# A change to a kernel

A Trainium2 kernel in raw Bass. Each change is traced through the code before it is run; then its result is given, and at the end why.

## The inputs

From the reference program:

~~~python
D_MODEL = 2048
BATCH = 1
SEQ = 256
DEPTH = 2
EPS = 1e-6
NEG = -1e30
QB = 128
MLA_HEADS = 8
MLA_Q_RANK = 384
MLA_KV_RANK = 128
MLA_NOPE = 64
MLA_ROPE = 32
MLA_V = 64
MLA_QK = MLA_NOPE + MLA_ROPE
ROPE_THETA = 10000.0
DIL_HEADS = 12
DIL_HD = 64
DIL_W = DIL_HEADS * DIL_HD
DIL_PATTERNS = ((128, 1), (512, 4), (2048, 16))
N_BUCKETS = 32
BUCKET_MAX_DIST = 1024
ML_HEADS = 4
ML_HD = 192
ML_W = ML_HEADS * ML_HD
ML_CONV = 5
ML_CHUNK = 128
ML_F_BIAS_LO = 3.0
ML_F_BIAS_HI = 6.0
N_GROUPS = 4
EXPERTS_PER_GROUP = 4
N_EXPERTS = N_GROUPS * EXPERTS_PER_GROUP
MOE_TOPK = 2
D_EXPERT = 512
IN_SIZES = (MLA_Q_RANK, MLA_KV_RANK, MLA_ROPE, DIL_W, DIL_W, DIL_W, ML_W, ML_W, ML_W, 4 * ML_HEADS)
C_IN = sum(IN_SIZES)
D_MIX = MLA_HEADS * MLA_V + DIL_W + ML_W
kernel_name = 'hybrid_mla_dilated_mlstm_hmoe_encoder'
~~~

The reference program's inputs, by name, type and shape:

~~~text
x: float32 [1, 256, 2048]
positions: int32 [1, 256]
rel_bias: float32 [32, 12]
norm_mix: float32 [2, 2048]
w_in: float32 [2, 2048, 5168]
mla_norm_cq: float32 [2, 384]
mla_w_uq: float32 [2, 384, 768]
mla_norm_ckv: float32 [2, 128]
mla_w_ukv: float32 [2, 128, 1024]
mla_q_norm: float32 [2, 96]
mla_k_norm: float32 [2, 96]
dil_q_norm: float32 [2, 64]
dil_k_norm: float32 [2, 64]
ml_conv_w: float32 [2, 5, 768]
ml_conv_b: float32 [2, 768]
ml_w_q: float32 [2, 4, 192, 192]
ml_w_k: float32 [2, 4, 192, 192]
ml_gate_bias: float32 [2, 2, 2, 4]
ml_out_norm: float32 [2, 768]
w_out: float32 [2, 2048, 2048]
norm_ffn: float32 [2, 2048]
router_group_w: float32 [2, 2048, 4]
router_group_b: float32 [2, 4]
router_expert_w: float32 [2, 2048, 16]
router_expert_b: float32 [2, 16]
moe_w_gate: float32 [2, 16, 2048, 512]
moe_w_up: float32 [2, 16, 2048, 512]
moe_w_down: float32 [2, 16, 512, 2048]
~~~

## The kernel

This version passes the check below. Parts that the changes do not touch are left out, as marked.

~~~python
from contextlib import ExitStack
import numpy as np
import concourse.bass as bass
from concourse import mybir
F32 = mybir.dt.float32
I32 = mybir.dt.int32
ALU = mybir.AluOpType
ACT = mybir.ActivationFunctionType
AX = mybir.AxisListType.X
P = 128
S = 256
NT = S // P
D = 2048
KT = D // P
DEPTH = 2
# ... lines 16 to 25 left out
H_M, HD_M, TAPS = 4, 192, 5
# ... lines 27 to 31 left out
NE = NG * EPG
CAP = 64
NE_PAD = NE + 2
CAP_T = CAP // NT
# ... lines 36 to 50 left out
CH = 256
# ... lines 52 to 76 left out
H_TOP = HD_M - P
# ... lines 78 to 83 left out
K_ID, K_FLIP, K_MASK = 0, P, 2 * P
# ... lines 85 to 114 left out
class Uses:
    def __init__(self, n):
        self.n, self.at = n, {}
        self.count = {"pre": [0] * n, "layer": [0] * n}
        self.part = "pre"
    def once(self, name, r):
        c = self.count[self.part]
        self.at[name] = (self.part, r, c[r])
        c[r] += 1
    def where(self, name):
        return self.at[name][1]
    def before(self, name, l=0):
        part, r, k = self.at[name]
# ... lines 128 to 134 stand in the diff
N_BPAIR = N_OUT // 2
TOKENS_EARLY, TOKENS_LATE = (0, 1), (4, 5, 2, 6, 3, 7)
K_B = KT - K_A
HB = K_B // 2
HALF_B = HB * CH
N_APAIR = N_OUT // 2
# ... lines 141 to 146 stand in the diff
    homes = [{(k, p): p * KT + k for k in range(KT) for p in range(2)}]
    for q in range(1, N_QUAD):
        left = [[homes[-1][k, p] for k in range(KT)] for p in range(2)]
# ... lines 150 to 152 left out
def plan_banks():
# ... lines 154 to 167 left out
    for d in range(2):
        b.once(f"rows{d}", 6 + d)
# ... lines 170 to 207 left out
    for j, bank in zip(TOKENS_EARLY + TOKENS_LATE, (2, 3, 4, 2, 3, 4, 0, 1)):
# ... lines 209 to 212 left out
        b.once(f"gx{n}_0", 4 + n % 4)
    for i in range(NE // 2):
        b.once(f"g0_{i}", 0)
# ... lines 216 to 221 stand in the diff
                b.once(f"gx{n}_{quad}", 4 + n % 4)
        b.once(f"u1_{i}", 3)
# ... lines 224 to 234 stand in the diff
    b.once(f"dy4_{NE // 2 - 1}", 4)
    for k in range(KT // 2):
        b.once(f"sc{k}_{NE // 2 - 1}", LAST_BANKS[k])
# ... lines 238 to 243 left out
    if at in MLA_AT:
# ... lines 245 to 317 left out
def build(nc, a, consts, onehot, lncount, out):
    with ExitStack() as ctx:
# ... lines 320 to 324 left out
        X = sb("X", [P, KT, S])
# ... lines 326 to 328 left out
        K = sb("K", [P, N_CONST])
# ... lines 330 to 356 left out
        ps = ctx.enter_context(nc.psum_tensor("ps", [P, 8, 512], F32))
# ... lines 358 to 363 left out
        ident, flip = K[:, K_ID:K_ID + P], K[:, K_FLIP:K_FLIP + P]
# ... lines 365 to 371 left out
        xtok = prf[:, 0:NT * D].rearrange("p (t d) -> p t d", t=NT)
        at = KT * S
        tri = prf[:, at:at + P]
        Sw = prf[0:2 * CAP, at + 704:at + 704 + S]
# ... lines 376 to 379 left out
        Y = probf[0:2 * CAP, 0:D]
# ... lines 381 to 436 left out
        def parts_of(h):
            lo, hi = h * HD_M, (h + 1) * HD_M
# ... lines 439 to 451 left out
        halves_in = {f"{n}{j}": sem(f"halves_in_{n}{j}") for n in ("g0", "u0", "g1", "u1", "dn0", "dn1") for j in range(2)}
# ... lines 453 to 462 left out
        def after(name, l, j=0, i=None, stride=0):
# ... lines 464 to 475 left out
        def bank(name):
            return ps[:, BANKS.where(name), :]
        def ready(name, l=0):
            return psum_full[BANKS.where(name)], BANKS.before(name, l) + 1
        def freed(name, l=0):
            return psum_free[BANKS.where(name)], BANKS.before(name, l)
        def copied(name, l=0):
            return psum_free[BANKS.where(name)], BANKS.before(name, l) + 1
        def made(name):
            return psum_full[BANKS.where(name)], 1
        def read(name):
            return psum_free[BANKS.where(name)], 1
# ... lines 488 to 538 left out
        def _(sp):
            sp.dma_start(par[:, :, :], a["params"]).then_inc(par_in, 16)
            def load_x(q):
                sp.dma_start(X[:, 4 * q:4 * q + 4, :], a["x_t"][:, 4 * q:4 * q + 4, :]).then_inc(x_in[q], 16)
            def load(name, l, src, width=SLOT):
                due = empty(name, l)
                if due:
                    sp.wait_ge(*due)
                sp.dma_start(slot(name)[:, 0:width], src).then_inc(slot_full[SLOTS.where(name)], 16)
            def load_gate(j, l):
                load(f"g0{j}_0", l, a["moe_w_gate"][l, j, 0])
            for l in range(DEPTH):
                due, part = empty("c0", l), KT // 4 * LAT[0][1]
                if due:
                    sp.wait_ge(*due)
                for q in range(4):
                    if l == 0:
                        load_x(q)
                    sp.dma_start(slot("c0")[:, q * part:(q + 1) * part], a["w_lat0"][l][:, q * part:(q + 1) * part]).then_inc(
                        c0_in[q] if q < 3 else slot_full[SLOTS.where("c0")], 16)
                if l:
                    sp.wait_ge(*ready(f"sc0_{NE // 2 - 1}", l - 1))
# ... lines 561 to 570 left out
                for j in range(N_OUT):
                    if j == 5:
                        sp.wait_ge(*copied(f"do{H_D // 2 - 1}", l))
                        sp.dma_start(w_rt.rearrange("p k c -> p (k c)"), a["w_router"][l]).then_inc(rw_in, 16)
# ... lines 575 to 583 left out
                def load_piece(reader, q):
# ... lines 585 to 587 left out
                    sp.wait_ge(*(ready(f"{reader}_0", l) if last else after(f"{reader}_piece", l, q)))
                    for name, src in source.items():
                        if IN_PIECES[name] == reader:
                            sp.dma_start(slot(name)[:, q * n:(q + 1) * n], src[:, q * n:(q + 1) * n]).then_inc(
                                slot_full[SLOTS.where(name)] if last else pieces_in[name], 16)
                def load_halves(n, w):
                    for lo, hi in ((0, 2), (2, 3), (3, 4)) if n in ("u1", "dn1") else ((0, 2), (2, 4)):
                        for j in range(2):
                            name = f"{n}{j}_{NE // 2 - 1}"
                            if lo == 0:
                                sp.wait_ge(*empty(name, l))
                            part = slice(lo * (SLOT // 4), hi * (SLOT // 4))
                            sp.dma_start(slot(name)[:, part], w[j][:, part]).then_inc(
                                halves_in[f"{n}{j}"] if lo == 0 else slot_full[SLOTS.where(name)] if hi == 4 else third_in[f"{n}{j}"], 16)
                for i in range(NE // 2 - 1):
# ... lines 603 to 611 left out
                    if i == 0:
                        load(EARLY, l, gate[l, 1, 1])
                        for q in range(4):
                            load_piece("g0", q)
                            load_piece("u0", q)
# ... lines 617 to 620 left out
                for n, w, half in (("g0", gate, 0), ("u0", up, 0), ("g1", gate, 1), ("u1", up, 1), ("dn0", down, 0), ("dn1", down, 1)):
# ... lines 622 to 624 left out
                wait_alone(sp, *after("flags", l))
                runs, due = sweep_due(sp)
                with sp.If(due > 0):
                    with sp.Fori(0, NE) as e:
                        sp.wait_ge(sweep_dve, runs * SWEEP_DVE + 4 + e * 2)
                        for n, (w, half) in enumerate(SWEEP_BLOCKS):
                            sp.dma_start(ring[:, n, :], half_of(w, e, half)).then_inc(sweep_load, 16)
                    wait_alone(sp, sweep_dve, runs * SWEEP_DVE + SWEEP_DVE)
            for k in range(KT // 2):
                sp.wait_ge(*copied(f"sc{k}_{NE // 2 - 1}", DEPTH - 1))
                sp.dma_start(out[:, 2 * k:2 * k + 2, :], X[:, 2 * k:2 * k + 2, :]).then_inc(done, 16)
            sp.wait_ge(done, 16 * KT // 2)
        @block.gpsimd
        def _(pool):
            pool.wait_ge(x_in[3], 16)
            pool.dma_start(K[:, :], consts).then_inc(const_in, 16)
# ... lines 641 to 652 left out
            for l in range(DEPTH):
                if l:
                    for k in range(KT // 2):
                        pool.wait_ge(*copied(f"sc{k}_{NE // 2 - 1}", l - 1))
                    pool.dma_start(x_dram, X[:, :, :]).then_inc(x_out, 16)
# ... lines 658 to 676 left out
                pool.dma_start(X[:, :, :], x_dram if l else a["x_t"]).then_inc(x_back, 16)
# ... lines 678 to 680 left out
            pool.wait_ge(x_back, 16 * DEPTH)
            pool.wait_ge(bias_out, 32 + 16 * (DEPTH - 1))
        @block.tensor
        def _(pe):
            def mm(o, lhsT, rhs, start=True, stop=True):
                return pe.matmul(o, lhsT, rhs, start=start, stop=stop, skip_group_check=True)
# ... lines 687 to 691 left out
            def project(name, l, w, t):
                if t == 0:
                    pe.wait_ge(*freed(name, l))
# ... lines 695 to 697 left out
                if t == NT - 1:
                    last.then_inc(*made(name))
            def attention(kind, pairs, s, l):
                if s >= 3:
                    u = s - 3
                    name = f"{kind}o{u}"
                    pe.wait_ge(*freed(name, l))
# ... lines 705 to 711 left out
                    last.then_inc(*made(name))
                if 1 <= s <= pairs:
                    u = s - 1
                    for j in range(2):
                        pe.wait_ge(*freed(f"{kind}s{2 * u + j}", l))
                        pe.wait_ge(*copied(f"{kind}t{u}{j if kind == 'a' else 0}", l))
                    for t in range(NT):
                        for j in range(2):
                            qk = qkT[0:QK_A, u % 2, j, :] if kind == "a" else qkT[j * HD_D:(j + 1) * HD_D, u % 2, 0, :]
                            last = mm(bank(f"{kind}s{2 * u + j}")[:, t * S:(t + 1) * S], qk[:, t * P:(t + 1) * P], qk[:, S:2 * S])
                            if t == NT - 1:
                                last.then_inc(*made(f"{kind}s{2 * u + j}"))
                if 2 <= s <= pairs + 1:
                    u = s - 2
                    for j in range(2):
                        h = 2 * u + j
                        name = f"{kind}p{h}"
                        pe.wait_ge(*freed(name, l))
# ... lines 730 to 734 left out
                        last.then_inc(*made(name))
                if s < pairs and kind == "d":
                    pe.wait_ge(*freed(f"dt{s}0", l))
# ... lines 738 to 741 left out
                    last.then_inc(*made(f"dt{s}0"))
                if s < pairs and kind == "a":
                    for j in range(2):
                        name, h = f"at{s}{j}", 2 * s + j
                        pe.wait_ge(*freed(name, l))
# ... lines 747 to 750 left out
                        last.then_inc(*made(name))
            def project_u(m, l):
# ... lines 753 to 755 left out
                pe.wait_ge(*freed(name, l))
# ... lines 757 to 759 left out
                last.then_inc(*made(name))
            def queries_keys(g, l):
# ... lines 762 to 764 left out
                for i in "ab":
                    pe.wait_ge(*freed(f"mq{i}{g}", l))
# ... lines 767 to 769 left out
                for n in range(2):
# ... lines 771 to 775 left out
                    if n == 0:
                        pe.wait_ge(*freed(f"mqc{g}", l))
                    mm(o[1][top, :], w_qk[:, n, a, P:HD_M], uc[:, a, :], True, False)
                    mm(o[1][low, :], w_qk[:, n, c, 0:H_TOP], uc[:, c, :], True, False)
                    if n == 1:
                        last_a.then_inc(*made(f"mqa{g}"))
                        last_b.then_inc(*made(f"mqb{g}"))
                    mm(o[1][top, :], w_qk[top, n, b, P:HD_M], uc[top, b, :], False, True)
                    last = mm(o[1][low, :], w_qk[low, n, b, 0:H_TOP], uc[low, b, :], False, True)
                last.then_inc(*made(f"mqc{g}"))
            def scores(g, l):
                for c in "abc":
                    pe.wait_ge(*copied(f"mq{c}{g}", l))
                for j in range(2):
                    pe.wait_ge(*freed(f"ms{2 * g + j}", l))
                for s in range(NT):
# ... lines 792 to 794 left out
                    for j in range(2):
                        rows = slice(j * H_TOP, (j + 1) * H_TOP)
                        last = mm(o[j], mqk[rows, 1, 1, s * P:(s + 1) * P], mqk[rows, 0, 1, :], False, True)
                        if s == NT - 1:
                            last.then_inc(*made(f"ms{2 * g + j}"))
            def values(g, l):
                pe.wait_ge(*copied(f"ms{g}", l))
                for d in range(2):
                    name = f"n{g}{d}"
                    pe.wait_ge(*freed(name, l))
# ... lines 805 to 810 left out
                    last.then_inc(*made(name))
            def mixed(l):
                pe.wait_ge(*after("y_ml", l))
                for j in range(5, KT // 2):
                    name = f"y{j}"
                    pe.wait_ge(*freed(name, l))
# ... lines 817 to 821 left out
                    last.then_inc(*made(name))
            def product_a(name, u, l):
# ... lines 824 to 837 left out
                pe.wait_ge(*freed(name, l))
# ... lines 839 to 843 left out
                last.then_inc(*made(name))
            def product_out(name, u, l):
# ... lines 846 to 861 left out
                pe.wait_ge(*freed(name, l))
# ... lines 863 to 866 left out
                last.then_inc(*made(name))
            for l in range(DEPTH):
                pe.wait_ge(*freed("c0", l))
# ... lines 870 to 876 left out
                last.then_inc(*made("c0"))
                for j, n in ((1, LAT[1][1]), (2, LAT[2][1])):
                    pe.wait_ge(*loaded(f"c{j}", l))
                    for t in range(NT):
                        project(f"c{j}", l, slot(f"c{j}")[:, 0:KT * n].rearrange("p (k c) -> p k c", k=KT), t)
                        if j == 1 and t == 1:
                            pe.wait_ge(*freed("ssq", l))
# ... lines 884 to 887 left out
                            last.then_inc(*made("ssq"))
                if l == 0:
                    pe.wait_ge(bias_in, 48)
                    mm(bank("bias")[0:H_D, :], rb, oh).then_inc(*made("bias"))
# ... lines 892 to 895 left out
                for t in range(NT):
                    pe.wait_ge(*freed(f"lat{t}", l))
                    for k in range(4):
                        last = pe.transpose(bank(f"lat{t}")[:, k * P:(k + 1) * P], PR[:, t, k * P:(k + 1) * P], ident)
                    last.then_inc(*made(f"lat{t}"))
# ... lines 901 to 903 left out
                for t in range(NT):
                    for j in range(4):
                        name = f"up{t}{j}"
                        pe.wait_ge(*freed(name, l))
# ... lines 908 to 914 left out
                        last.then_inc(*made(name))
# ... lines 916 to 918 left out
                for d in range(2):
                    pe.wait_ge(*freed(f"rows{d}", l))
# ... lines 921 to 924 left out
                    last.then_inc(*made(f"rows{d}"))
# ... lines 926 to 929 left out
                def product(name, u):
# ... lines 931 to 944 left out
                    pe.wait_ge(*freed(name, l))
                    for k in range(HK):
                        last = mm(bank(name)[:, half * CH:(half + 1) * CH], lhs[:, k, :], rhs[:, k, :], first and k == 0, k == HK - 1)
                    last.then_inc(*made(name))
                def step(at):
                    if at == 3:
                        pe.wait_ge(*freed("gcols", l))
# ... lines 952 to 957 left out
                        last.then_inc(*made("gcols"))
# ... lines 959 to 1003 left out
                def by_token(j):
                    t, g = j // (KT // 4), j % (KT // 4)
                    pe.wait_ge(*freed(f"xt{j}", l))
                    for q in range(4):
                        last = pe.transpose(bank(f"xt{j}")[:, q * P:(q + 1) * P], X[:, 4 * g + q, t * P:(t + 1) * P], ident)
                    last.then_inc(*made(f"xt{j}"))
                def route(j):
                    pe.wait_ge(*copied(f"b{('c21', 'c12')[j % 2]}_{j // 2}", l))
                    if j == 0:
                        pe.wait_ge(*after("w_rg", l))
                        pe.wait_ge(*freed("route", l))
# ... lines 1015 to 1018 left out
                    if j == N_OUT - 1:
                        last.then_inc(*made("route"))
# ... lines 1021 to 1032 left out
                pe.wait_ge(*freed("ss2", l))
# ... lines 1034 to 1040 left out
                last.then_inc(*made("ss2"))
                pe.wait_ge(*freed("lg", l))
# ... lines 1043 to 1045 left out
                last.then_inc(*made("lg"))
# ... lines 1047 to 1050 left out
                for name, w in (("rank", tri), ("count", ones[:, :])):
                    pe.wait_ge(*freed(name, l))
                    for t in range(NT):
                        last = mm(bank(name)[:, t * NE:(t + 1) * NE], w, picked[:, t, 0:NE])
                    last.then_inc(*made(name))
                by_token(TOKENS_LATE[-1])
                def gather(quad, ns):
                    for n in ns:
                        name = f"gx{n}_{quad}"
                        pe.wait_ge(*freed(name, l))
# ... lines 1061 to 1068 left out
                        last.then_inc(*made(name))
# ... lines 1070 to 1076 left out
                def expert(n, i, quarters=range(4)):
                    name = f"{n}_{i}"
                    w = [slot(f"{n}{j}_{i}").rearrange("p (k c) -> p k c", k=KT) for j in range(2)]
                    if 0 in quarters:
                        for j in range(2):
                            block_in(f"{n}{j}_{i}")
                        pe.wait_ge(*freed(name, l))
                    for q in quarters:
                        if i == NE // 2 - 1 and q == 2 and n == "u1":
                            for j in range(2):
                                pe.wait_ge(third_in[f"{n}{j}"], 16 * (l + 1))
                        elif i == NE // 2 - 1 and q == (3 if n == "u1" else 2):
                            for j in range(2):
                                pe.wait_ge(*loaded(f"{n}{j}_{i}", l))
                        for k in range(4 * q, 4 * q + 4):
                            if n == "g0" and i % 2 == 0 and k % 2 == 0:
                                pe.wait_ge(*copied(f"gx{k // 2}_{i // 2}", l))
                            for j in range(2):
                                own_rows = slice(j * CAP, (j + 1) * CAP)
                                last = mm(bank(name)[own_rows, 0:CH], xg(k, i)[:, own_rows], w[j][:, k, :], k == 0, k == KT - 1)
                        if q == 3:
                            last.then_inc(*made(name))
                        elif i == 0 and (q + 1) % (4 // PIECES[n]) == 0:
                            last.then_inc(*signal(f"{n}_piece"))
                def turn_h(half, i):
                    name = f"ht{half}_{i}"
                    pe.wait_ge(*copied(f"u{half}_{i}", l))
                    pe.wait_ge(*freed(name, l))
                    for q in range(2):
                        last = pe.transpose(bank(name)[:, q * 2 * CAP:(q + 1) * 2 * CAP], gated[:, (2 * half + q) * P:(2 * half + q + 1) * P], ident)
# ... lines 1107 to 1122 stand in the diff
                    for t in range(NT):
                        last = pe.transpose(bank(f"sw_{i}")[0:2 * CAP, t * P:(t + 1) * P], Gw[:, t, :], ident)
                    last.then_inc(*made(f"sw_{i}"))
                def written(i):
                    pe.wait_ge(*copied(f"sw_{i}", l))
                    for n in range(4):
                        pe.wait_ge(*copied(f"dy{n}_{i}", l))
                gather(0, (0, 1, 2))
                for q in range(4):
                    expert("g0", 0, (q,))
                    expert("u0", 0, (q,))
                    gather(0, range(2 * q + 3, min(2 * q + 5, PARTS)))
                for i in range(NE // 2):
# ... lines 1136 to 1159 stand in the diff
                        gather(gathered_in(i), range(PARTS // 2))
# ... lines 1161 to 1175 stand in the diff
                    def down(name, half, lo, hi):
                        w = [slot(f"dn{half}{j}_{i}").rearrange("p (n k c) -> p n k c", n=4, k=4) for j in range(2)]
                        pe.wait_ge(*freed(name, l))
                        for k in range(4):
                            if k == 2 and (half, lo) == (0, 0):
                                pe.wait_ge(*copied(f"ht1_{i}", l))
                            for j in range(2):
                                own_rows = slice(j * CAP, (j + 1) * CAP)
                                last = mm(bank(name)[own_rows, 0:(hi - lo) * CH], hs[:, k, own_rows], w[j][:, lo:hi, k, :], k == 0, k == 3)
                        last.then_inc(*made(name))
# ... lines 1186 to 1188 left out
                    if i == NE // 2 - 1:
# ... lines 1190 to 1196 left out
                        scatter(i, (0, 1))
# ... lines 1198 to 1217 left out
                with nc.body(f"sweep_{l}", valid_engines=[mybir.EngineType.PE]):
# ... lines 1219 to 1230 left out
                    for k in range(KT):
                        for t in range(NT):
                            last = mm(ps[:, k // 2, k % 2 * S + t * P:k % 2 * S + (t + 1) * P], xtok[:, t, k * P:(k + 1) * P], diag[:, t, :])
                    last.then_inc(sweep_pe, 1)
                    wait_alone(pe, sweep_dve, runs * SWEEP_DVE + 4)
                    with pe.Fori(0, NE) as e:
                        pe.wait_ge(sweep_load, runs * (NE * 96) + 96 + e * 96)
                        pe.wait_ge(sweep_dve, runs * SWEEP_DVE + 4 + e * 2)
                        for n in range(4):
                            w = ring[:, n, :].rearrange("p (k c) -> p k c", k=KT)
                            for q in range(2):
                                for k in range(KT):
                                    last = mm(ps[:, n, q * S:(q + 1) * S], w[:, k, q * P:(q + 1) * P], XN[:, k, :], k == 0, k == KT - 1)
                        last.then_inc(sweep_pe, 1)
                        pe.wait_ge(sweep_dve, runs * SWEEP_DVE + 5 + e * 2)
                        for half in range(2):
                            w = ring[:, 4 + half, :].rearrange("p (n k c) -> p n k c", n=4, k=4)
                            for q in range(KT // 2):
                                o = ps[:, (4 + q // 2) if half == 0 else q // 2, q % 2 * S:(q % 2 + 1) * S]
                                for k in range(4):
                                    last = mm(o, w[:, q // 2, k, q % 2 * P:(q % 2 + 1) * P], hT[:, k, :], k == 0, k == 3)
                            last.then_inc(sweep_pe, 1)
                    wait_alone(pe, sweep_dve, runs * SWEEP_DVE + SWEEP_DVE)
                    pe.br(f"all_placed_{l}")
                nc.switch_bb(f"all_placed_{l}")
                for n in (3, 4):
                    pe.wait_ge(*copied(f"dy{n}_{NE // 2 - 1}", l))
                    scatter(NE // 2 - 1, (n + 3,))
        def pcol(l, r):
            return par[:, l, r:r + 1]
        def pcol96(l, r):
            return par96[:, l, r:r + 1]
        def t_h(ap, h):
            return ap.rearrange("p t (h w) -> p t h w", h=h)
# ... lines 1265 to 1272 left out
        def cells(u):
# ... lines 1274 to 1278 left out
            edges = sorted({0, CH} | {lo for lo, _, _ in one + two})
            found = []
            for lo, hi in zip(edges, edges[1:]):
                at = [next(c + lo - first for first, c, n in part if first <= lo < first + n) for part in (one, two)]
                found.append((lo, hi - lo, at[0], at[1]))
# ... lines 1284 to 1291 left out
        def _(dve):
# ... lines 1293 to 1321 left out
            def gained(k, l):
                dve.tensor_scalar(XN[:, k, :], X[:, k, :], pcol(l, R_MIX + k), None, ALU.mult).then_inc(*signal("xg_even"))
# ... lines 1324 to 1339 left out
            def convolve(j, l):
                s = j - TAPS // 2
                lo, hi = max(0, -s), S - max(0, s)
# ... lines 1343 to 1400 left out
            for l in range(DEPTH):
# ... lines 1402 to 1539 left out
                def evict(name, u):
# ... lines 1541 to 1548 left out
                    for lo, n, ca, cb in cells(u):
                        to, plus = {"p6": ((0, cb), (1, ca)), "w": ((1, cb), (1, ca)), "p5": ((1, cb), (1, cb)),
# ... lines 1551 to 1856 left out
                def tokens_of_quad(quad):
                    for t in range(NT):
                        for j in range(QUAD):
                            ins = one_hot(Gm[:, t, j * CAP_T:(j + 1) * CAP_T], t, QUAD * quad + j, seen)
                        ins.then_inc(*signal("gm"))
                def add_moe(i, ks):
                    for k in ks:
                        name = f"sc{k}_{i}"
                        dve.wait_ge(*ready(name, l))
                        x = X[:, 2 * k:2 * k + 2, :].rearrange("p k s -> p (k s)")
                        if i == 0:
                            dve.tensor_copy(x, bank(name)).then_inc(*read(name))
                        else:
                            dve.tensor_tensor(x, x, bank(name), ALU.add).then_inc(*read(name))
                own.wait()
                tokens_of_quad(0)
                dve.wait_ge(*ready("count", l))
                dve.tensor_reduce(rs1[:, 4, 0:1], bank("count")[:, 0:NT * NE], AX, ALU.max).then_inc(*read("count"))
                dve.wait_ge(*copied("count", l))
                do(dve.tensor_tensor(fl[:, 1:2], fl[:, 1:2], fl[:, 0:1], ALU.add))
                do(dve.tensor_scalar(fl[:, 0:1], rs1[:, 4, 0:1], float(CAP_T), None, ALU.is_gt))
# ... lines 1878 to 1897 left out
                def slots_kept(i):
                    dve.wait_ge(*ready(f"sw_{i}", l))
                    dve.tensor_copy(Sw, bank(f"sw_{i}")[0:2 * CAP, 0:S]).then_inc(*read(f"sw_{i}"))
# ... lines 1901 to 1903 left out
                own.wait()
                for i in range(NE // 2):
# ... lines 1906 to 1912 stand in the diff
                        dve.tensor_tensor(gated[:, half * CH:(half + 1) * CH], sgs[:, half * CH:(half + 1) * CH],
                                          bank(f"u{half}_{i}")[0:2 * CAP, 0:CH], ALU.mult).then_inc(*read(f"u{half}_{i}"))
                        if half == 0:
                            if i % 2 == 0 and i // 2 + 1 < N_QUAD:
# ... lines 1917 to 1941 stand in the diff
                    for t in range(NT):
                        ins = dve.tensor_scalar(diag[:, t, :], ident, rstd2[:, t:t + 1], None, ALU.mult)
# ... lines 1944 to 1954 left out
                    with dve.Fori(0, NE) as e:
# ... lines 1956 to 1963 left out
                        for k in range(KT // 2):
                            dve.wait_ge(sweep_pe, runs * SWEEP_PE + (5 + k // 4) + e * 3)
                            x = X[:, 2 * k:2 * k + 2, :].rearrange("p k s -> p (k s)")
                            ins = dve.tensor_tensor(x, x, ps[:, (4 + k) % 8, :], ALU.add)
                        ins.then_inc(sweep_dve, 1)
                    wait_alone(dve, sweep_dve, runs * SWEEP_DVE + SWEEP_DVE)
                for k in range(KT // 2):
                    if l + 1 < DEPTH:
                        dve.wait_ge(*copied(f"sc{k}_{NE // 2 - 1}", l))
                        gained(2 * k, l + 1)
                    if k in (2, 4):
                        add_moe(NE // 2 - 1, (5 + k // 2,))
        @block.scalar
        def _(act):
# ... lines 1978 to 1981 left out
            def gained(k, l):
                act.activation(XN[:, k, :], X[:, k, :], ACT.Copy, scale=pcol(l, R_MIX + k)).then_inc(*signal("xg_odd"))
            act.wait_ge(ones_set, 2)
            own.did(act.activation(scr[:, 2048:2049], ones[:, 0:1], ACT.Copy))
# ... lines 1986 to 1990 left out
            def keep(name, l, lo, w):
                act.wait_ge(*ready(name, l))
                for t in range(NT):
                    ins = act.activation(PR[:, t, lo:lo + w], bank(name)[:, t * CH:t * CH + w], ACT.Copy, scale=rstd_x[:, t:t + 1])
                ins.then_inc(*read(name))
            for l in range(DEPTH):
                def attention(kind, pairs, cols, s):
                    if s >= 3:
# ... lines 1999 to 2001 left out
                        if kind == "a":
                            act.activation(y_t(u), src, ACT.Copy).then_inc(*read(f"ao{u}"))
                        else:
                            act.activation(y_t(4 + u), src.rearrange("p (t n) -> p t n", t=NT), ACT.Copy).then_inc(*read(f"do{u}"))
# ... lines 2006 to 2032 left out
                for q in range(4):
                    act.activation(SQ[:, 4 * q:4 * q + 4, :].rearrange("p k s -> p (k s)"),
                                   X[:, 4 * q:4 * q + 4, :].rearrange("p k s -> p (k s)"), ACT.Square).then_inc(*signal("sq"))
# ... lines 2036 to 2053 left out
                for t in range(NT):
                    for j in range(2):
                        name = f"up{t}{j}"
                        act.wait_ge(*ready(name, l))
                        act.activation(q_mla[:, t, j * 384:(j + 1) * 384], bank(name)[:, 0:384], ACT.Copy).then_inc(*read(name))
# ... lines 2059 to 2068 left out
                for d in range(2):
                    act.wait_ge(*ready(f"rows{d}", l))
# ... lines 2071 to 2116 left out
                for j in range(2 * N_PAIR, N_SEQ):
                    for t in range(NT):
                        if t == NT - 1:
                            act.wait_ge(*ready(f"m{j}", l))
                            c = MO + (j - (N_SEQ - 3)) * CH
                            act.activation(PR[:, :, c:c + CH], bank(f"m{j}").rearrange("p (t c) -> p t c", t=NT), ACT.Copy).then_inc(*read(f"m{j}"))
# ... lines 2123 to 2128 left out
                def queries(g):
# ... lines 2130 to 2132 left out
                    for c, i in (("a", 0), ("c", 1)):
                        act.wait_ge(*ready(f"mq{c}{g}", l))
                        act.activation(mqk[:, 0, i, :], bank(f"mq{c}{g}")[:, 0:S], ACT.Copy)
                        act.activation(mqk[:, 1, i, :], bank(f"mq{c}{g}")[:, S:2 * S], ACT.Copy, scale=HD_M ** -0.5).then_inc(*read(f"mq{c}{g}"))
# ... lines 2137 to 2181 left out
                def by_token(j):
                    act.wait_ge(*ready(f"xt{j}", l))
                    act.activation(xtok[:, j // (KT // 4), j % (KT // 4) * 512:(j % (KT // 4) + 1) * 512], bank(f"xt{j}"), ACT.Copy).then_inc(*read(f"xt{j}"))
                for n in range(N_OUT):
# ... lines 2186 to 2189 left out
                    act.activation(sq_x[:, n % 2, :], X[:, 2 * j:2 * j + 2, :].rearrange("p k s -> p (k s)"), ACT.Square).then_inc(*signal("sq2"))
# ... lines 2191 to 2203 left out
                def gathered(quad, ns):
                    for n in ns:
                        name = f"gx{n}_{quad}"
                        act.wait_ge(*ready(name, l))
                        for q in range(2):
                            for p in range(2):
                                k = 2 * n + q
                                src = bank(name)[:, q * S:(q + 1) * S].rearrange("p (t a r) -> p t a r", t=NT, r=CAP_T)[:, :, 2 * p:2 * p + 2, :]
                                ins = act.activation(xg(k, 2 * quad + p).rearrange("p (j t r) -> p t j r", j=2, t=NT), src, ACT.Copy,
# ... lines 2213 to 2217 left out
                for i in range(NE // 2):
                    if i == NE // 2 - 1:
                        wait_alone(act, *after("flags", l))
                        runs, due = sweep_due(act)
                    for half in range(2):
                        act.wait_ge(*ready(f"g{half}_{i}", l))
# ... lines 2224 to 2232 stand in the diff
                        for half in range(2):
                            ins = act.activation(sg[:, half, :], ps[:, 2 * half, :], ACT.Silu)
                        ins.then_inc(sweep_act, 1)
                    wait_alone(act, sweep_dve, runs * SWEEP_DVE + SWEEP_DVE)
                if l + 1 < DEPTH:
                    for k in range(KT // 2):
                        act.wait_ge(*copied(f"sc{k}_{NE // 2 - 1}", l))
                        gained(2 * k + 1, l + 1)
INPUTS = ["positions", "rel_bias"]
def tiled(w, cols):
    lead, (rows, c) = w.shape[:-2], w.shape[-2:]
    w = w.reshape(*lead, rows // P, P, c // cols, cols)
    n = len(lead)
    w = w.transpose(*range(n), n + 2, n + 1, n, n + 3)
    return w.reshape(*lead, c // cols, P, rows // P * cols)
def laid_out(inputs):
# ... lines 2249 to 2252 left out
    mqk = np.concatenate([tiled(w[n].reshape(DEPTH, W_M, HD_M), HD_M)[:, 0] for n in ("ml_w_q", "ml_w_k")], axis=2)
    def by_chunk(rows):
        tiles = rows.reshape(DEPTH, -1, P, N_OUT, CH).transpose(0, 3, 1, 2, 4).reshape(DEPTH, -1, TILES, P, CH)
        return tiles.transpose(0, 1, 3, 2, 4).reshape(DEPTH, -1, P, SLOT)
    router = np.concatenate([w["router_group_w"], w["router_expert_w"], np.zeros((DEPTH, D, P // GROUPS - NG - NE), np.float32)], axis=2)
    def columns(*rows):
        return np.concatenate([r.reshape(DEPTH, -1, P) for r in rows], axis=1).transpose(2, 0, 1)
# ... lines 2260 to 2262 left out
    biases = np.concatenate([w["ml_gate_bias"].reshape(DEPTH, -1), w["router_group_b"], w["router_expert_b"]], axis=1)
    x_t = w["x"][0].T.reshape(KT, P, S).transpose(1, 0, 2)
    return {"w_lat0": tiled(early[:, :, :LAT[1][0]], LAT[0][1])[:, 0], "w_lat12": tiled(early[:, :, LAT[1][0]:], LAT[1][1]),
            "w_main": tiled(w_in[:, :, D_DQ:C_IN - 4 * H_M], CH), "w_up": up, "w_mqk": mqk,
            "w_out_a": w["w_out"][:, :K_A * P].reshape(DEPTH, K_A, P, N_OUT, CH)[:, list(A_ROWS)].transpose(0, 3, 2, 1, 4).reshape(DEPTH, N_OUT, P, 2 * HALF_A), "w_out_b": w["w_out"][:, K_A * P:].reshape(DEPTH, K_B, P, N_BPAIR, 2, CH).transpose(0, 3, 2, 4, 1, 5).reshape(DEPTH, N_BPAIR, P, 4 * HALF_B), "w_router": tiled(router, P // GROUPS)[:, 0], "params": params, "params96": params96, "biases": biases, "x_t": x_t,
# ... lines 2268 to 2283 left out
~~~

## The check

Each version is built for the chip and then run in the instruction-level simulator with its race detector on. The run must end, and the outputs must be finite and agree with the reference within bounds. A version can fail by a data race, a semaphore race, a deadlock, NaN or inf, wrong values, a read of memory that it has not written, or a refusal by the build. The simulator fills memory that was never written with NaN and refuses most reads of bytes that still belong to an earlier tile.

## Change 1, to the kernel above

~~~diff
--- before.py
+++ after.py
@@ -128,7 +128,6 @@
         if part == "pre":
             return k
         return self.count["pre"][r] + l * self.count["layer"][r] + k
-SCATTER_BANKS = (1, 2, 0, 1, 2, 0, 1, 2)
 LAST_BANKS = (1, 2, 3, 0, 1, 2, 3, 0)
 B_PRODUCTS = ("p1", "p6", "p5", "c11", "w", "c12", "c21")
 B_BANKS = ({"p1": 6, "c11": 6, "p6": 7, "w": 7, "c21": 7, "p5": 0, "c12": 0}, {"p1": 6, "c11": 6, "p6": 1, "w": 1, "c21": 1, "p5": 0, "c12": 0})
@@ -141,6 +140,10 @@
 HA = K_A // 2
 HALF_A = HA * CH
 A_ROWS = (0, 1, 4, 5, 6, 2, 3, 7, 8, 9)
+BY_HALF = tuple((slice((2 * t + j) * CAP_T, (2 * t + j + 1) * CAP_T), slice((2 * j + t) * CAP_T, (2 * j + t + 1) * CAP_T))
+                for t in range(NT) for j in range(2))
+def remade_in(k):
+    return 3 if k < KT // 4 else 4
 def gathered_in(i):
     return (i + 1) // 2 if i % 2 and i + 1 < NE // 2 else None
 def plan_homes():
@@ -216,6 +219,9 @@
         b.once(f"u0_{i}", 1)
         b.once(f"g1_{i}", 2)
         b.once(f"ht0_{i}", 0)
+        if i >= 1:
+            for k in range(KT // 2):
+                b.once(f"sc{k}_{i - 1}", 4 + k % 4)
         quad = gathered_in(i)
         if quad:
             for n in range(PARTS // 2):
@@ -224,11 +230,7 @@
         if quad:
             for n in range(PARTS // 2, PARTS):
                 b.once(f"gx{n}_{quad}", 4 + n % 4)
-        for k in range(KT // 2):
-            if k == KT // 4:
-                b.once(f"ht1_{i}", 3)
-            if i >= 1:
-                b.once(f"sc{k}_{i - 1}", SCATTER_BANKS[k] if i < NE // 2 - 1 else 4 + k % 4)
+        b.once(f"ht1_{i}", 3)
         b.once(f"sw_{i}", 0)
         for n in range(4):
             b.once(f"dy{n}_{i}", 4 + n)
@@ -1107,16 +1109,21 @@
                     last.then_inc(*made(name))
                 def scatter(i, ks):
                     for k in ks:
-                        name = f"sc{k}_{i}"
-                        pe.wait_ge(*freed(name, l))
-                        if i == 0:
-                            for q in range(2):
-                                for t in range(NT):
-                                    c = q * S + t * P
-                                    mm(bank(name)[:, c:c + P], xtok[:, t, (2 * k + q) * P:(2 * k + q + 1) * P], ident, q == 0 and t == 0, False)
+                        pe.wait_ge(*freed(f"sc{k}_{i}", l))
+                    remade = i == remade_in(ks[0])
+                    for k in ks if remade else ():
                         for q in range(2):
-                            last = mm(bank(name)[:, q * S:(q + 1) * S], Y[:, (2 * k + q) * P:(2 * k + q + 1) * P], Sw, i > 0, True)
-                        last.then_inc(*made(name))
+                            for t in range(NT):
+                                c = q * S + t * P
+                                mm(bank(f"sc{k}_{i}")[:, c:c + P], xtok[:, t, (2 * k + q) * P:(2 * k + q + 1) * P], ident, q == 0 and t == 0, False)
+                    for crossed in range(2):
+                        for q in range(2):
+                            for n, k in enumerate(ks):
+                                for t in ((n + crossed) % 2,) if len(ks) == 2 else (crossed,):
+                                    rows, c = slice(t * CAP, (t + 1) * CAP), q * S + t * P
+                                    last = mm(bank(f"sc{k}_{i}")[:, c:c + P], Y[rows, (2 * k + q) * P:(2 * k + q + 1) * P], Sw[rows, t * P:(t + 1) * P], not remade, True)
+                                    if crossed and q:
+                                        last.then_inc(*made(f"sc{k}_{i}"))
                 def slots_turned(i):
                     pe.wait_ge(*freed(f"sw_{i}", l))
                     pe.wait_ge(*after("gw", l, i))
@@ -1136,24 +1143,22 @@
                     if i == NE // 2 - 1:
                         wait_alone(pe, *after("flags", l))
                         runs, due = sweep_due(pe)
-                    if i == NE // 2 - 1:
+                    if i:
                         expert("g0", i, (0, 1))
                         written(i - 1)
                         scatter(i - 1, (0, 1))
                         expert("g0", i, (2, 3))
+                        scatter(i - 1, (2, 3))
                         expert("u0", i, (0, 1))
-                        scatter(i - 1, (2, 3))
+                        scatter(i - 1, (4, 5))
                         expert("u0", i, (2, 3))
+                        scatter(i - 1, (6, 7))
+                    if i == NE // 2 - 1:
                         expert("g1", i, (0, 1))
                         turn_h(0, i)
-                        scatter(i - 1, (4, 5))
                         expert("g1", i, (2, 3))
-                        scatter(i - 1, (6, 7))
                         slots_turned(i)
                     else:
-                        if i:
-                            expert("g0", i)
-                            expert("u0", i)
                         expert("g1", i)
                         turn_h(0, i)
                     if gathered_in(i):
@@ -1161,15 +1166,7 @@
                     expert("u1", i)
                     if gathered_in(i):
                         gather(gathered_in(i), range(PARTS // 2, PARTS))
-                    if i == 0:
-                        turn_h(1, 0)
-                    elif i == NE // 2 - 1:
-                        turn_h(1, i)
-                    else:
-                        written(i - 1)
-                        scatter(i - 1, range(KT // 4))
-                        turn_h(1, i)
-                        scatter(i - 1, range(KT // 4, KT // 2))
+                    turn_h(1, i)
                     if i < NE // 2 - 1:
                         slots_turned(i)
                     pe.wait_ge(*copied(f"ht0_{i}", l))
@@ -1906,7 +1903,8 @@
                     if i == NE // 2 - 1:
                         dve.wait_ge(*after("flags", l))
                         runs, due = sweep_due(dve)
-                        add_moe(i - 1, range(KT // 4))
+                    if i:
+                        add_moe(i - 1, range(KT // 2))
                     for half in range(2):
                         dve.wait_ge(*copied(f"g{half}_{i}", l))
                         dve.wait_ge(*ready(f"u{half}_{i}", l))
@@ -1917,25 +1915,22 @@
                                 tokens_of_quad(i // 2 + 1)
                             for t in range(NT):
                                 for j in range(2):
-                                    c = j * CAP + t * CAP_T
+                                    c = t * CAP + j * CAP_T
                                     ins = one_hot(Gw[:, t, c:c + CAP_T], t, 2 * i + j, comb)
                             ins.then_inc(*signal("gw"))
-                        elif 1 <= i < NE // 2 - 1:
-                            add_moe(i - 1, range(KT // 4))
                         dve.wait_ge(*ready(f"ht{half}_{i}", l))
                         dve.tensor_copy(hs[:, 2 * half:2 * half + 2, :].rearrange("p k n -> p (k n)"), bank(f"ht{half}_{i}")[:, 0:4 * CAP]).then_inc(*read(f"ht{half}_{i}"))
                         if half == 0 and i == NE // 2 - 1:
-                            add_moe(i - 1, range(KT // 4, KT // 2))
                             slots_kept(i)
                     if i < NE // 2 - 1:
-                        if i >= 1:
-                            add_moe(i - 1, range(KT // 4, KT // 2))
                         slots_kept(i)
                     last = i == NE // 2 - 1
-                    for n, lo, w in ((1, 512, 512), (3, 1536, CH), (4, 1536 + CH, CH)) if last else ((1, 512, 512), (3, 1536, 512)):
+                    for n, lo, w in ((1, 512, 512), (4, 1536 + CH, CH)) if last else ((1, 512, 512), (3, 1536, 512)):
                         dve.wait_ge(*ready(f"dy{n}_{i}", l))
-                        dve.tensor_copy(Y[:, lo:lo + w], bank(f"dy{n}_{i}")[0:2 * CAP, 0:w]).then_inc(*read(f"dy{n}_{i}"))
-                        if last and n != 3:
+                        for to, at in BY_HALF:
+                            ins = dve.tensor_copy(Y[to, lo:lo + w], bank(f"dy{n}_{i}")[at, 0:w])
+                        ins.then_inc(*read(f"dy{n}_{i}"))
+                        if last:
                             add_moe(i, {1: (0, 1, 2, 3), 4: (4, 5)}[n])
                 with dve.If(due > 0):
                     dve.scalar_tensor_tensor(comb2, rank[:, :, 0:NE], CAP_T - 0.5, comb[:, :, 0:NE], ALU.is_gt, ALU.mult).then_inc(sweep_dve, 1)
@@ -2224,9 +2219,11 @@
                         act.activation(sgs[:, half * CH:(half + 1) * CH], bank(f"g{half}_{i}")[0:2 * CAP, 0:CH], ACT.Silu).then_inc(*read(f"g{half}_{i}"))
                     if gathered_in(i):
                         gathered(gathered_in(i), range(PARTS))
-                    for n in (0, 2):
+                    for n, w in ((0, 512), (2, 512), (3, CH)) if i == NE // 2 - 1 else ((0, 512), (2, 512)):
                         act.wait_ge(*ready(f"dy{n}_{i}", l))
-                        act.activation(Y[:, n * 512:(n + 1) * 512], bank(f"dy{n}_{i}")[0:2 * CAP, :], ACT.Copy).then_inc(*read(f"dy{n}_{i}"))
+                        for to, at in BY_HALF:
+                            ins = act.activation(Y[to, n * 512:n * 512 + w], bank(f"dy{n}_{i}")[at, 0:w], ACT.Copy)
+                        ins.then_inc(*read(f"dy{n}_{i}"))
                 with act.If(due > 0):
                     with act.Fori(0, NE) as e:
                         act.wait_ge(sweep_pe, runs * SWEEP_PE + 4 + e * 3)
~~~

### Trace

1. Hunks in order.
   - `SCATTER_BANKS` goes.
   - `BY_HALF` and `remade_in` arrive.
   - `plan_banks` plans all `sc{k}_{i-1}` on bank `4 + k % 4`, before the `gx` of that trip; `ht1` keeps bank 3.
   - `scatter` seeds from `xtok` at another `i` and uses 64-row operands.
   - The PE loop moves the scatters into `g0`/`u0`.
   - DVE `add_moe(i - 1, ...)` moves to the head of the trip.
   - The `Gw` column order changes.
   - DVE and ACT copy `dy` into `Y` in four 32-partition parts, and the last `dy3` moves to ACT.

2. Slot order. `NE` is 16, so there are eight trips; `CAP` 64, `CAP_T` 32, `NT` 2. `xg(...)` is filled as `(j t r)`, and `down` writes `own_rows` `j*64`, so a `dy` row group sits at `(2j+t)*32`. `BY_HALF` gives, for (t,j) = (0,0),(0,1),(1,0),(1,1), `to` 0, 32, 64, 96 and `at` 0, 64, 32, 96. `Gw` now uses `c = t*64 + j*32`: 0, 32, 64, 96. The transposed rows of `Sw` are therefore in the same order as the rows of `Y`. The two permutations agree.

3. Does using only `Sw[rows, t*P:(t+1)*P]` lose anything? The slots of tile `t` carry tokens of tile `t` only, since `one_hot(Gw[:, t, c:...], t, ...)` writes only that half. The off-diagonal blocks contribute zero, so skipping them is exact. The transpose still reads all 128 columns of `Gw[:, t, :]`, and the unwritten half then depends on an initial clear. That clear is in left-out lines; the old layout left half of each `t` unwritten as well, in 32-column stripes. The printed lines show no partial clear.

4. Legality. `Y[to, ...]` and `bank[at, 0:w]` start at multiples of 32 and span 32 partitions. Each copy has one tensor input, so the two-input quadrant rule does not apply. `Y` is SBUF and the source is fp32 PSUM, readable by both VectorE and ScalarE. The matmul operands `Y[rows]` and `Sw[rows]` both start at 0 or both at 64, matching row tiles, as `scores` already does with `mqk[rows, ...]`.

5. Accumulation flags. Not remade: `start` is `not remade` = True on every matmul, each on its own 128 columns (q*256 + t*128). By the Trainium skill's PSUM page, `first_mm` clears bits of the whole bank but not data, so four single-shot writes to disjoint columns keep their values. Remade: only q=0,t=0 starts; the other three seeds find clear bits and overwrite; the four row matmuls have start False and add. Values hold.

6. Is x added exactly once? `add_moe` with i == 0 does `tensor_copy(x, bank)`, replacing X by the first contribution alone. At i=3, k 0..3 are seeded with `xtok`; at i=4, k 4..7 are. `remade_in(ks[0])` over pairs (0,1),(2,3),(4,5),(6,7) gives 3,3,4,4, so no pair straddles. `scatter(3, ...)` runs in trip 4 and `scatter(4, ...)` in trip 5. Is `xtok` alive then? Trip 5 gathers quad 3 and the later sweep reads `xtok[:, t, ...]`, so the region holds x through that point. Each k gets x once.

7. Bank order, 4 to 7. Plan per trip: `sc0..7_{i-1}`, `gx0..3`, `gx4..7`, `dy0..3`. PE in trip 1: g0 half, `written(0)`, sc (0,1), g0 rest, sc (2,3), u0, sc (4,5), u0 rest, sc (6,7), then the gathers, then `down`. Per bank the orders match; bank 4 sees dy0_0, sc0_0, sc4_0, gx0, gx4, dy0_1. Bank 0: g0, ht0, sw; bank 3: u1, ht1. Trip 7 issues `slots_turned` before `u1`, which leaves the bank 0 order intact.

8. Deadlock? `scatter(i-1, (4,5))` waits for sc0/sc1 to be read. DVE is at the head of trip i in `add_moe(i - 1, range(8))`, which waits only on `ready(sc0...)`, already issued. DVE reached there after the `dy1`/`dy3` copies of the previous trip, which PE made earlier. `written(i-1)` waits for ACT's dy0/dy2, and ACT's earlier `gathered` depends on gathers PE issued before `down`. In trip 7 both engines wait for `flags`, set earlier. No cycle.

9. Overwrites. `slots_kept(i)` rewrites `Sw` after `ready(sw_i)`; DVE has also waited for sc7_{i-1}, the last reader. `Y` is rewritten after `ready(dyn_i)`, which PE makes after all of `scatter(i-1)`; matmuls complete in program order by the skill's TensorE page. `Gw` for trip i follows `ready(sw_{i-1})`.

10. Does `made` fire early? The increment is at crossed=1, q=1, once per k, on that bank's fourth row matmul. For (0,1) the sequence is k0t0, k1t1, k0t0, k1t1, k0t1, k1t0, k0t1, k1t0. One increment per bank.

11. Row tiles into one bank. The skill warns that different row tiles must not write one bank at the same time. In pairs, k0t1 follows k1t1 on the same row group; k1t1 started after k0t0 with equal length, so overlap in one bank is averted. The single calls `scatter(NE // 2 - 1, (n + 3,))` run t0 q0, t0 q1, t1 q0, t1 q1 in one bank with nothing between. That is an exposure on k 6 and 7; whether the check orders PE instructions by queue is not settled by the printed lines.

12. Last trip. ACT copies dy3 columns 1536..1791, DVE dy1 and dy4. Each `dy` still gets one `read`. `copied(dy3_7)` guards sc6 (columns 1536..1791) and `copied(dy4_7)` guards sc7 (1792..2047). DVE does `add_moe(7, 0..3)` before dy4; the PE lines between are left out, but DVE had the same order before, with dy3 added.

13. Weighing. Values, bank orders, overwrites and waits close. The riskiest access is the single-k scatter with two row tiles in one bank; for the pairs the crossed order closes it, and for the single calls only PE program order does. A pass is the likelier forecast, with a bank conflict as the main alternative.

Verdict before the run: it passes the check (chance of passing: 72 in 100).

### Result

The version failed with a data race.

~~~text
PsumBankConflict: PSUM bank conflict (core 0): PE WRITE(ps) and the earlier PE WRITE(ps) both use PSUM bank 4, partitions 0-31, and nothing orders them: the earlier instruction is PE instruction #1698 and engine PE is only synchronized with PE instructions through #1679. PSUM collision: two Tensor Engine matmuls from different row tiles (stationary operands at SBUF partitions 0 and 64, tiling mode 64x128) write the same PSUM bank quadrant (partitions 0-127 and 0-127) without ordering. The PE array runs different row tiles of one tiling mode concurrently; on trn2 this is NRT error 1004 (PSUM_COLLISION) at 4 or more fp32 columns per matmul and silently wrong sums at 1-2 columns.
Prior Instruction I-3068 :  PE Matmult out=[dt.float32@ps_set+2304:[[4096, 128], [1, 128]]] in=[dt.float32@PR_set+4800:[[10344, 64], [1, 128]], dt.float32@prob_set+128:[[2048, 64], [1, 128]]] start_tensor_calc=True stop_tensor_calc=True tile_size=(64, 128) tile_position=(0, 0) 
Current Instruction I-3070 :  PE Matmult out=[dt.float32@ps_set+2176:[[4096, 128], [1, 128]]] in=[dt.float32@PR_set+666944:[[10344, 64], [1, 128]], dt.float32@prob_set+131072:[[2048, 64], [1, 128]]] start_tensor_calc=True stop_tensor_calc=True tile_size=(64, 128) tile_position=(64, 0) 
~~~

## Trying a fix

Both writes belong to one paired call of `scatter`. With 512 columns per bank, the prior output at 2304 is bank 4, column 256 (q=1, t=0); the current one at 2176 is bank 4, column 128 (q=0, t=1). So the first k of the pair writes from row tile 0, the second k's q=1, t=1 matmul follows, and the first k returns at `crossed` 1 from row tile 64. Step 11 called the pairs closed by the alternation, but that orders only row tile 64 with itself. PE is synchronized only through #1679, before #1698. The 64-row `rows` operands set this off. A repair must make PE wait for the first half's completion; at the head of `crossed` 1 one wait serves pairs and single calls, keeping both row tiles in use.

~~~diff
--- before.py
+++ after.py
@@ -453,4 +453,5 @@
         third_in = {f"{n}{j}": sem(f"third_in_{n}{j}") for n in ("u1", "dn1") for j in range(2)}
         halves_in = {f"{n}{j}": sem(f"halves_in_{n}{j}") for n in ("g0", "u0", "g1", "u1", "dn0", "dn1") for j in range(2)}
+        rows_apart, apart = sem("rows_apart"), [0]
         x_out, x_back = sem("x_out"), sem("x_back")
         x_in, c0_in = [sem(f"x_in{q}") for q in range(4)], [sem(f"c0_in{q}") for q in range(3)]
@@ -1118,4 +1119,7 @@
                                 mm(bank(f"sc{k}_{i}")[:, c:c + P], xtok[:, t, (2 * k + q) * P:(2 * k + q + 1) * P], ident, q == 0 and t == 0, False)
                     for crossed in range(2):
+                        if crossed:
+                            apart[0] += len(ks)
+                            pe.wait_ge(rows_apart, apart[0])
                         for q in range(2):
                             for n, k in enumerate(ks):
@@ -1123,6 +1127,6 @@
                                     rows, c = slice(t * CAP, (t + 1) * CAP), q * S + t * P
                                     last = mm(bank(f"sc{k}_{i}")[:, c:c + P], Y[rows, (2 * k + q) * P:(2 * k + q + 1) * P], Sw[rows, t * P:(t + 1) * P], not remade, True)
-                                    if crossed and q:
-                                        last.then_inc(*made(f"sc{k}_{i}"))
+                                    if q:
+                                        last.then_inc(*(made(f"sc{k}_{i}") if crossed else (rows_apart, 1)))
                 def slots_turned(i):
                     pe.wait_ge(*freed(f"sw_{i}", l))
~~~

Each k's q=1 matmul of the first half raises `rows_apart` once, so a call adds `len(ks)`, and PE waits for exactly that total before its second half. Increments of a later call are issued after this wait, so they cannot race with it. The total over two layers is 128. The wait needs only PE's own earlier matmuls, so no cycle arises. One more semaphore and a fault hidden behind this one remain the risks; both seem moderate. Chance of passing: 80 in 100.

The patched version passed the check.

The run confirms that with the wait on `rows_apart` the check meets no conflict and no fault behind it; the patched version was not run on a chip. The patch cures the fault: a call's second half starts only when both first-half increments, or the single one, have arrived. It gives up overlap between the two halves of a call, and leaves the two row tiles of a pair free to overlap within each half. The printed single calls pass through the same wait. The wait is not the only possible repair, as the text before the run says it must be: the 128-row operands of the kernel before the change also leave one row tile per bank. The total of 128 relies on the eight `sc` names per trip in `plan_banks`, because some of the last trip's calls are in left-out lines.

## Why change 1 failed

The deciding rule is in the message and in the Trainium skill's PSUM page: different row tiles of one tiling mode may not write one quadrant of a bank at the same time, and software must synchronise them. Queue order does not satisfy it. In `scatter`, the kernel before the change used whole `Y[:, ...]` and `Sw`, so one 128-row tile wrote each of its banks.

On a chip (not run), the named pair may be spaced by k1t1 on its row group, which no rule guarantees. The failing version's single calls issue q1t0 and then q0t1 adjacently into one bank, where the pages give error 1004, so harm is likely.

The trace in hindsight. Step 11 went wrong. It cited the row-tile rule, then closed the pairs with "k1t1 started after k0t0 with equal length, so overlap in one bank is averted". That timing argument was assumed to count as ordering. No printed wait stands between `crossed` 0 and 1 in the failing version, so the diff already showed two row tiles writing one bank unordered.

The step also left the single calls as an exposure that the printed lines do not settle. The same rule settled them, since `(n + 3,)` puts t0 and t1 next to each other in one bank. Step 13 repeated both errors.

Step 4 holds: `scores` is a precedent for the start partitions. It is none for two row tiles in one bank quadrant, since each 64-row group `j` there has its own output `o[j]`, whose definition is in left-out lines.

To carry over. When a change splits a matmul's contraction into row tiles, list for each quadrant of each PSUM bank which row groups write it. Two row groups of one tiling mode in one bank quadrant need an ordering by the earlier matmul's completion, such as a semaphore wait; queue order, or other matmuls issued between them, does not provide it.
